# A change to a kernel

A Trainium2 kernel in raw Bass. Each change is traced through the code before it is run; then its result is given, and at the end why.

## The inputs

From the reference program:

~~~python
D_MODEL = 2048
BATCH = 1
SEQ = 256
DEPTH = 1
DEC_BATCH = 8
DEC_SEQ = 4
PAST_LEN = 2048
PAGE_SIZE = 128
GDN_HEADS = 8
GDN_DK = 128
GDN_DV = 128
GDN_CONV = 4
MLSTM_HEADS = 8
MLSTM_DK = 128
MLSTM_DV = 128
D_FF = 5632
FFN_CONV = 3
CHUNK = 64
EPS = 1e-6
GDN_QK = GDN_HEADS * GDN_DK
GDN_V = GDN_HEADS * GDN_DV
GDN_QKV = 2 * GDN_QK + GDN_V
ML_QK = MLSTM_HEADS * MLSTM_DK
ML_V = MLSTM_HEADS * MLSTM_DV
ML_QKV = 2 * ML_QK + ML_V
IN_SIZES = (GDN_QKV, GDN_V, GDN_HEADS, GDN_HEADS, ML_QKV, MLSTM_HEADS, MLSTM_HEADS, ML_V, D_MODEL, D_MODEL)
IN_COLS = sum(IN_SIZES)
kernel_name = 'hybrid_gdn_mlstm_convffn_step'
~~~

The reference program's inputs, by name, type and shape:

~~~text
x_prompt: float32 [1, 256, 2048]
x_sample: float32 [8, 4, 2048]
state_gdn_conv: float32 [1, 8, 3, 3072]
state_gdn_S: float32 [1, 8, 8, 128, 128]
state_ml_C: float32 [1, 8, 8, 128, 128]
state_ml_n: float32 [1, 8, 8, 128]
state_ml_m: float32 [1, 8, 8]
state_ffn_conv: float32 [1, 8, 2, 11264]
norm_mix_w: float32 [1, 2048]
w_in: float32 [1, 2048, 12320]
gdn_conv_w: float32 [1, 4, 3072]
gdn_A_log: float32 [1, 8]
gdn_dt_bias: float32 [1, 8]
gdn_norm_w: float32 [1, 128]
w_branch_a: float32 [1, 1024, 2048]
ml_b_i: float32 [1, 8]
ml_b_f: float32 [1, 8]
w_branch_b: float32 [1, 1024, 2048]
w_out: float32 [1, 2048, 2048]
norm_ffn_w: float32 [1, 2048]
w_up: float32 [1, 2048, 11264]
ffn_conv_w: float32 [1, 3, 11264]
w_down: float32 [1, 5632, 2048]
norm_final_w: float32 [2048]
~~~

## The kernel

This version passes the check below. Parts that the changes do not touch are left out, as marked.

~~~python
import concourse.bass as bass
from concourse import mybir
from concourse.alu_op_type import AluOpType as ALU
from contextlib import ExitStack
P = 128
F32 = mybir.dt.float32
F32R = mybir.dt.float32r
ACT = mybir.ActivationFunctionType
EPS = 1e-6
NEG = -1e30
SIG_MIN = -40.0
EXP_LN = "natural_log_exp_and_others"
# ... lines 13 to 19 left out
class Steps:
    def __init__(self, sem, names):
        self.sem, self.names, self.at = sem, names.split(), 0
        assert len(set(self.names)) == len(self.names)
    def done(self, name):
        assert self.names[self.at % len(self.names)] == name, (name, self.names[self.at % len(self.names)])
        self.at += 1
        return self.sem, 1
    def after(self, name, r=0):
        return self.sem, r * len(self.names) + self.names.index(name) + 1
    def before(self, r):
        return self.sem, r * len(self.names)
# ... lines 32 to 41 left out
def build(nc, a, o):
    D = a["w_in"].shape[1]
    KT = D // P
    TP = a["x_prompt"].shape[1]
    NB, L = a["x_sample"].shape[0], a["x_sample"].shape[1]
    TS = NB * L
    T = TP + TS
    CH = 128
    NCH = TP // CH
    H = a["state_gdn_S"].shape[2]
# ... lines 52 to 56 left out
    GW, FW = GPAD + TP + NB * GS, FPAD + TP + NB * FS
    GV, FV = GW - GPAD, FW - FPAD
# ... lines 59 to 67 left out
    QSCALE = float(P) ** -0.5
    PARTS = [(P, 0, 0), (P, P, 1), (TS, TP, 2)]
# ... lines 70 to 74 left out
    MR = 2 * T + TS + NB
# ... lines 76 to 83 left out
    m_scr = nc.dram_tensor("mlstm_rows", [H, MR], F32, kind="Internal").ap()
    q_gate, q_branch, q_out, q_ffn = 16, 24, 28, 32
# ... lines 86 to 92 stand in the diff
        end = nc.sbuf_usable_end
        top = (nc.sbuf_base + 31) // 32 * 32
        def size_of(shape):
# ... lines 96 to 99 left out
        class Region:
            def __init__(self, at, nbytes):
                self.at, self.end = at, at + nbytes
                assert self.end <= end, (self.end, end)
            def put(self, name, shape, dt=F32):
                n = size_of(shape)
                assert self.at + n <= self.end, (name, self.at + n - self.end)
                t = nc.alloc_sbuf_tensor_at(name, shape, dt, offset=self.at)
                self.at += n
                return t
# ... lines 110 to 112 left out
        b_gq = b_lo + 4 * 4 * P * 4
        n_gq = 37152
# ... lines 115 to 123 left out
        def tiles(name, at, n, dt=F32):
            return nc.alloc_sbuf_tensor_at(name, [P, n, T], dt, offset=at)
        zm = tiles("mqkvo", b_zm, 4 * H)
# ... lines 127 to 143 left out
        mx = Region(b_mx, end - b_mx)
        ident = mx.put("ident", [P, P])
        ones = mx.put("ones", [P, P])
        incl = mx.put("mask_chunk", [P, P])
# ... lines 148 to 153 stand in the diff
        wn = mx.put("norm_w", [P, 3, KT])
        wgn = mx.put("gdn_norm_w_t", [P, 1])
        eps = mx.put("eps_col", [P, 1])
# ... lines 157 to 165 left out
        s1 = Region(b_e, 2 * H * TB)
        g_row, m_row = s1.put("gdn_rows_sb", [H, 3, T]), s1.put("mlstm_rows_sb", [H, MR])
# ... lines 168 to 177 stand in the diff
        gq = [sx.put(f"gdn_qkv{i}", [P, 3, GW]) for i in range(2)]
        sg_at = sx.at
        sg = sx.put("sig", [P, 3 * GV + T])
        s6 = Region(sg_at, size_of([P, 3 * GV + T]))
        rn = s6.put("rn", [P, 2, T])
        sq = s6.put("sq", [P, 2, T])
        qkv = sx.put("qkv", [P, 3, T])
        grow = sx.put("gdn_rows_b", [P, 3, T])
        s2 = Region(sx.at, 4 * TB)
        dec, bd, nt0, psb = (sx.put(n, [P, T]) for n in ("decay", "beta_decay", "nt0", "p_sb"))
        cv = s2.put("conv_out", [P, 3 * GV])
# ... lines 189 to 204 stand in the diff
        ss = sy.put("S_sample", [P, NB, P])
        oldr = sy.put("gdn_old", [P, 3 * H, OLD])
        g_lrow = sy.put("gdn_last_rows", [NR, 3, P])
        s8 = Region(b_scr, n_scr)
        kw, vt = s8.put("kw", [P, 3, P]), s8.put("vt", [P, 3, P + 1])
# ... lines 210 to 215 stand in the diff
        ctn = s8.put("ct_n", [P, P + 1])
        cout = s8.put("C_prompt", [P, P])
# ... lines 218 to 224 stand in the diff
        u_out = s10.put("ffn_last_sel", [P, 8, FPAD * (1 + NB)])
        u_lrow = s10.put("ffn_last_rows", [FPAD * (1 + NB), 2, NG])
# ... lines 227 to 235 left out
        ps = ctx.enter_context(nc.psum_tensor("products", [P, 4, NG], F32))
        pm = ctx.enter_context(nc.psum_tensor("mixer", [P, 4, NG], F32))
        bo, bw, bu = pm[:, 3], ps[:, 2], ps[:, 3]
        def sem(name):
            return ctx.enter_context(nc.semaphore(name))
# ... lines 241 to 248 left out
        stored, ss_out, cs_out = sem("outputs_stored"), sem("S_stored"), sem("C_stored")
        lrow_out, y_out = sem("last_rows_stored"), sem("y_stored")
        st_a = Steps(sem("start_act"), "sq0 sq1 sq2 lnp lns expp exps " + " ".join(f"hi{f}" for f in range(KT)) + " smhi")
        st_d = Steps(sem("start_dve"), "xs0 xs1 xs2 cw nw ns old0 old1 old2 " + " ".join(f"lo{f}" for f in range(KT)) + " smlo")
# ... lines 253 to 280 stand in the diff
        vt_ones, uu_zero = sem("vt_ones_set"), sem("u_pads_zero")
        br_d = Steps(sem("branch_dve"), "s0 s1 lo0 lo1 s2 s3 lo2 lo3")
        ot_t = Steps(sem("out_pe"), "x0 x1 x2 x3")
# ... lines 284 to 304 left out
        def spaced(ap, step):
            return bass.AP(tensor=ap.tensor, offset=ap.offset, ap=list(ap.ap)[:-1] + [[step, NB], [1, L]])
        def one(t, i):
# ... lines 308 to 313 stand in the diff
            eng.nop(nofuse=True)
        def freed(g, m):
            return bank_free, 4 * g + (m + 5)
        def in_place(kind, i, m=3):
            return freed(QUAD_OF[kind, i], m)
# ... lines 319 to 331 left out
        def _(sp):
# ... lines 333 to 434 left out
        def _(pool):
            made = [0]
            def done(instruction):
                made[0] += 1
                instruction.then_inc(consts, 1)
                pool.wait_ge(consts, made[0])
            def keep(t, pattern, base, channel, fill=0.0, op=ALU.is_ge):
                done(pool.affine_select(out=t, in_=t, compare_op=op, fill=fill, base=base,
                                        pattern=pattern, channel_multiplier=channel))
# ... lines 444 to 459 left out
            for k in range(NLEV):
# ... lines 461 to 464 left out
                keep(half, [[-2 * s, P // (2 * s)], [0, s]], 0, 1)
                keep(half, [[2 * s, P // (2 * s)], [0, s]], s - 1, -1)
# ... lines 467 to 472 stand in the diff
                    pool.wait_ge(*prep_d.after("cv23", h - 2))
                    pool.wait_ge(*prep_a.after("c2", h - 2))
                    pool.wait_ge(*prep_p.after("lb", h - 2))
                old = oldr[:].rearrange("p (t h) n -> p h t n", h=H)[:, h]
# ... lines 477 to 483 stand in the diff
                    pool.wait_ge(*prep_t.after("last", h - 1))
                pool.tensor_copy(g_last[:, :, 0:GPAD], g[:, :, TP:TP + GPAD]).then_inc(*prep_p.done("la"))
# ... lines 486 to 492 left out
                pool.tensor_scalar(sg[:, 0:3 * GV], cv[:], SIG_MIN, None, ALU.max).then_inc(*prep_p.done("clamp"))
# ... lines 494 to 496 left out
                pool.tensor_tensor(z[:], z[:], sg[:, 3 * GV:], ALU.mult).then_inc(*prep_p.done("zz"))
# ... lines 498 to 500 left out
                pool.tensor_tensor(sq[:], qkv[:, 0:2], qkv[:, 0:2], ALU.mult).then_inc(*prep_p.done("sq"))
                pool.wait_ge(grow_in, 16 * (h + 1))
                if h >= 2:
                    pool.wait_ge(*scan_d.before(h - 1))
                    pool.wait_ge(*scan_p.before(h - 1))
# ... lines 506 to 513 stand in the diff
                pool.wait_ge(*scan_a.after("vn_s", h))
                if h:
                    pool.wait_ge(*scan_t.before(h))
                else:
# ... lines 518 to 525 stand in the diff
                pool.tensor_tensor(ss[:], ss[:], ec[:, NCH:].unsqueeze(2).to_broadcast([P, NB, P]), ALU.mult)\
                    .then_inc(*scan_p.done("sse"))
                yield 17
                pool.wait_ge(*scan_d.after("go", h))
# ... lines 530 to 540 stand in the diff
                                   ALU.mult).then_inc(*mp.done("cs"))
# ... lines 542 to 592 left out
        def _(act):
# ... lines 594 to 627 left out
            def gates_rows():
# ... lines 629 to 642 left out
                nc.scalar.activation(g_row[:, 2], sp_out[:, 1], ACT.Exp, scale=-1.0).then_inc(*gate_a.done("beta"))
                yield 12
# ... lines 645 to 650 stand in the diff
                yield 15
# ... lines 652 to 667 left out
            def evacuate(t):
                (kind, i), m = ORDER[t // 4], t % 4
                act.wait_ge(blocks, 4 * (t + 1))
                src = ps[:, t % 2, 0:T]
# ... lines 672 to 694 left out
                else:
# ... lines 696 to 698 left out
                    if m == 0 and i == 5:
                        for steps in (scan_d, scan_a, scan_p, scan_t):
                            act.wait_ge(*steps.before(H))
# ... lines 702 to 708 stand in the diff
                act.wait_ge(*old_p.before(h + 1))
                for steps in (prep_d, prep_p, prep_t):
                    act.wait_ge(*steps.before(h))
                for t in range(3):
                    nc.scalar.activation(cv[:, t * GV:(t + 1) * GV], g[:, t, 0:GV], ACT.Copy,
                                         scale=gcw[:, 0, t * H + h:t * H + h + 1]).then_inc(*prep_a.done(f"c{t}"))
# ... lines 715 to 739 left out
                act.wait_ge(*prep_a.after("rn1", h))
                nc.scalar.activation(rn[:], rn[:], ACT.Exp, scale=-0.5).then_inc(*prep_a.done("rn2"))
                yield 10
# ... lines 743 to 759 stand in the diff
                    if l == 1:
                        nc.scalar.activation(psb[0:TS, TP:T], pm[0:TS, 2, TP:T], ACT.Copy).then_inc(*prep_a.done("psb1s"))
                    nc.scalar.activation(psb[:, 0:TP], pm[:, 2, 0:TP], ACT.Copy).then_inc(*prep_a.done(f"psb{l}"))
# ... lines 763 to 765 left out
            def scan(h):
# ... lines 767 to 772 left out
                act.wait_ge(*scan_t.after("T1", h))
# ... lines 774 to 783 stand in the diff
                nc.scalar.activation(sqo[:], bo[:, 0:T], ACT.Square).then_inc(*scan_a.done("sqo"))
# ... lines 785 to 815 left out
            def mlstm(i):
                yield 0
                act.wait_ge(*md_.after("Ds", i))
                nc.scalar.activation(md[:, 0:TP + P], md[:, 0:TP + P], ACT.Exp).then_inc(*ma.done("d1"))
                nc.scalar.activation(md[0:TS, TP + P:], md[0:TS, TP + P:], ACT.Exp).then_inc(*ma.done("d2"))
# ... lines 821 to 832 stand in the diff
                    nc.scalar.activation(cts[:, 4 * half:4 * half + 4].rearrange("p b k -> p (b k)"), bank,
                                         ACT.Copy).then_inc(*ma.done(f"ct{half}"))
# ... lines 835 to 856 left out
                act.wait_ge(*md_.after("ho", i))
                nc.scalar.activation(one(mh_hi, i), mh[:], ACT.Copy).then_inc(*ma.done("hi"))
# ... lines 859 to 865 stand in the diff
                if slot and slot % 4 == 0:
# ... lines 867 to 896 left out
            with act.Fori(0, 4) as i:
# ... lines 898 to 901 left out
                def evacuate(m, done):
                    act.wait_ge(*freed(i + g_out, m))
                    nc.scalar.activation(one(f_hi, 4 * i + m), one(x2, 4 * i + m), ACT.Copy,
                                         scale=wn[:, 1, bass.ds(4 * i + m, 1)]).then_inc(*ot_a.done(f"hi{m}"))
# ... lines 906 to 913 left out
            for c, n in enumerate(CHUNKS):
                def up(i, tail_next):
                    r = i + g0
                    def tap(dst, m, name, offset):
                        act.wait_ge(*freed(2 * i + (g + (offset > 0)), m))
                        nc.scalar.activation(dst[:, m], uu[:, m, 0:FV], ACT.Copy,
                                             scale=fcw[:, 0, bass.ds(4 * r + (m + offset), 1)]).then_inc(*up_a.done(f"{name}{m}"))
# ... lines 921 to 970 left out
        def _(dve):
            tt, tc, ts, stt = nc.vector.tensor_tensor, nc.vector.tensor_copy, nc.vector.tensor_scalar, nc.vector.scalar_tensor_tensor
# ... lines 973 to 985 left out
            nc.vector.tensor_copy(n_s[:].rearrange("p b h -> p (b h)"), pm[:, 0, 256:256 + NB * H]).then_inc(*st_d.done("ns"))
# ... lines 987 to 998 left out
            def g(name, instruction):
                instruction.then_inc(*gate_d.done(name))
                step(gate_d, name)
# ... lines 1002 to 1009 left out
            def gates_rows():
# ... lines 1011 to 1043 left out
                g("gl2", tt(seqd(e_row[:]), seqd(G)[..., L - 1:].to_broadcast([H, NB, L]), seqd(G), ALU.subtract))
                yield 15
# ... lines 1046 to 1052 stand in the diff
                g("b1", tc(b_row[:, 0:CH], cum[1][:, 1, 0:CH]))
                g("b2", ts(b_row[:, CH:TP], cum[1][:, 1, CH:TP], cum[1][:, 1, CH - 1:CH], None, ALU.add))
# ... lines 1055 to 1061 left out
                cm_p, cm_s = cmx[0][:], cmx[1][:]
# ... lines 1063 to 1078 left out
                yield 26
                g("sw1", ts(cm_p[:, 0:TP], c_row[:, 0:TP], mxl[:, 0:1], None, ALU.subtract))
# ... lines 1081 to 1094 stand in the diff
                    if then:
                        step(prep_d, name, h)
# ... lines 1097 to 1113 left out
                cv3, sg3 = cv[:].rearrange("p (t g) -> p t g", t=3), sg[:, 0:3 * GV].rearrange("p (t g) -> p t g", t=3)
# ... lines 1115 to 1141 left out
                def part(t, n, cc):
# ... lines 1143 to 1172 left out
                yield 24
                dve.wait_ge(*prep_t.after("xx6", h))
# ... lines 1175 to 1181 stand in the diff
                dve.wait_ge(*scan_t.after("u0", h))
                dve.wait_ge(ss_out, 32 * h)
# ... lines 1184 to 1192 left out
                d("rs", stt(r_s[:], bw[0:TS, 3 * P:], nbeta[0:TS, 2, h:h + 1], bv[0:TS, 2], ALU.mult, ALU.add))
                yield 16
# ... lines 1195 to 1204 stand in the diff
                yield 19
                dve.wait_ge(*scan_a.after("hi", h))
# ... lines 1207 to 1214 left out
            def mlstm(i):
                def d(name, instruction):
                    instruction.then_inc(*md_.done(name))
# ... lines 1218 to 1256 left out
                dve.wait_ge(*ma.after("so3", i))
                d("ho", tt(mh[:], mh[:], so[:], ALU.mult))
# ... lines 1259 to 1267 stand in the diff
            front(dve, lambda slot: split_lo(0, slot + 3, 4),
                  [Lane(0, gates_rows())] + [Lane(PREP_AT[h], prepare(h)) for h in range(H)]
# ... lines 1270 to 1316 left out
            for c, n in enumerate(CHUNKS):
# ... lines 1318 to 1378 left out
                else:
                    for i in range(4):
                        at = 4 * n * i
# ... lines 1382 to 1389 left out
        def _(pe):
            mm = nc.tensor.matmul
            def turn(out, in_, n):
                return nc.tensor.transpose(out, in_, ident[0:n, 0:n])
# ... lines 1394 to 1414 left out
            def gates_rows():
                yield 2
                pe.wait_ge(*st_d.after("smlo"))
                for k in range(KT):
                    last = product(pm[:, 3, 0:T], sm_hi[:, k], sm_lo[:, k], h_hi[:, k], h_lo[:, k], k == 0, k == KT - 1)
# ... lines 1420 to 1439 stand in the diff
                pe.wait_ge(*prep_d.before(h))
                for t in range(3):
# ... lines 1442 to 1446 left out
                for t in range(2):
                    last = mm(pm[:, t, 0:T], ones[:], sq[:, t], start=True, stop=True)
                last.then_inc(*prep_t.done("norm"))
# ... lines 1450 to 1456 stand in the diff
                    pe.wait_ge(*gate_d.after("nbB"))
                for n, t0, c in PARTS:
                    cc = slice(t0, t0 + n)
# ... lines 1460 to 1466 stand in the diff
                last.then_inc(*prep_t.done("kq"))
                yield 12
                pe.wait_ge(*prep_d.after("xt2", h))
                for n, t0, c in PARTS:
# ... lines 1471 to 1483 stand in the diff
                        cc = slice(t0, t0 + n)
                        last = mm(pm[0:n, 2, cc], nt[0:n, cc], xx[0:n, 0, cc], start=True, stop=True)
# ... lines 1486 to 1488 left out
                    for n, t0, c in parts:
                        cc = slice(t0, t0 + n)
# ... lines 1491 to 1501 left out
                for c in range(NCH):
                    last = mm(pm[0:64, 1, 64 * c:64 * c + 64], psb[64:P, 64 * c:64 * c + 64], xx[64:P, 1, P * c + 64:P * c + P],
# ... lines 1504 to 1510 stand in the diff
                pe.wait_ge(*scan_d.before(h))
                pe.wait_ge(*scan_a.before(h))
# ... lines 1513 to 1524 left out
                mm(bw[:, 2 * P:3 * P], xx[:, 1, c1], rr[:], start=True, stop=True).then_inc(*scan_t.done("T1"))
                yield 6
# ... lines 1527 to 1533 stand in the diff
                mm(bo[:, c1], S[:], qe[:, c1], start=True, stop=False)
# ... lines 1535 to 1563 stand in the diff
                if i == 0:
# ... lines 1565 to 1575 stand in the diff
                mm(pm[0:TS, 2, TP + P:MS], k_t[:, TP:T], q_t[:, TP:T], start=True, stop=True).then_inc(*mt.done("kq"))
                yield 1
                pe.wait_ge(cs_in, 16 * (i + 1))
                for half, bank in enumerate((pm[:, 3], bw)):
                    for b in range(4):
                        last = turn(bank[:, b * P:(b + 1) * P], cs[i % 2][:, 4 * half + b], P)
# ... lines 1582 to 1588 stand in the diff
                    last = mm(pm[:, bank, P:TP], lhs[1], mpt[:, TP:TP + P], start=False, stop=True)
                last.then_inc(*mt.done("num"))
# ... lines 1591 to 1597 left out
                for b in range(NB):
                    cc = slice(b * L, b * L + L)
# ... lines 1600 to 1603 left out
                pe.wait_ge(*md_.after("ns2", i))
# ... lines 1605 to 1613 stand in the diff
                if j == 0:
                    pe.wait_ge(bank_free, t + 3)
                pe.wait_ge(lo_ready, slot + 1)
                for k in range(4):
                    kk = 4 * j + k
# ... lines 1619 to 1623 left out
            def column_tile(q, b0, n, bank, free, x_hi, x_lo, ring, mixer=None, stages=0, b_all=0, n_all=16, x_last=None):
                pe.wait_ge(bank_free, free)
                for j in range(n):
# ... lines 1627 to 1629 left out
                    hi, lo = ring_slot(whi, whi2, b0 + j, ring), ring_slot(wlo, wlo2, b0 + j, ring)
                    for k in range(4):
                        kk = 4 * j + k
# ... lines 1633 to 1648 left out
            with pe.Fori(0, 4) as i:
                for u in range(4):
                    x_hi, x_lo = ((go_hi, go_lo), (mh_hi, mh_lo))[u % 2]
                    pe.wait_ge(bank_free, 8 * i + (4 * g_branch + 2 * u + 2))
                    for j in range(4):
                        pe.wait_ge(lo_ready, 16 * (i + q_branch) + (4 * u + j + 1))
                        for k in range(4):
                            kk = 2 * j + k // 2
# ... lines 1657 to 1737 left out
    one = lambda n: (1, x[0]) + arrays[n].shape[2:]
# ... lines 1739 to 1744 left out
~~~

## The check

Each version is built for the chip and then run in the instruction-level simulator with its race detector on. The run must end, and the outputs must be finite and agree with the reference within bounds. A version can fail by a data race, a semaphore race, a deadlock, NaN or inf, wrong values, a read of memory that it has not written, or a refusal by the build. The simulator fills memory that was never written with NaN and refuses most reads of bytes that still belong to an earlier tile.

## Change 1, to the kernel above

~~~diff
--- before.py
+++ after.py
@@ -86,7 +86,7 @@
     g_gate, g_branch, g_out, g_ffn = 16, 24, 32, 36
     assert len(ORDER) == q_branch
     CHUNKS = [4, 4, 3]
-    N_CONST = 5 + 4 * 2 - 1 + 4 * 6 + 3 + 1
+    N_CONST = 5 + 4 * 2 - 1 + 4 * 6 + 3 + 1 + 9 + 5
     N_STORED, N_GROW, N_LROW = 4, 2 * H, 2 * H + 4 * sum(CHUNKS)
     ctx = ExitStack()
     with ctx:
@@ -148,6 +148,7 @@
         incl_s = mx.put("mask_seq", [TS, TS])
         lev = mx.put("mask_level", [P, NLEV, P])
         seq = mx.put("seq_of", [TS, NB])
+        seq2, seq4 = mx.put("seq_of_pair", [P, 2]), mx.put("seq_of_four", [2 * TS, 4])
         gcw = mx.put("gdn_conv_w_t", [P, GC, 3 * H])
         cols = mx.put("token_cols", [P, 5, 3, H])
         nbeta = mx.put("minus_beta", [P, 3, H])
@@ -168,10 +169,11 @@
         sp_in, sp_out = s1.put("sp_in", [H, 3, T]), s1.put("sp_out", [H, 3, T])
         c_row, e_row = s1.put("c_row", [H, T]), s1.put("e_row", [H, T])
         b_row, mmx = s1.put("b_row", [H, T]), s1.put("m_max", [H, T])
-        s1b = Region(b_gq + n_gq - 4224, 4224)
+        s1b = Region(b_gq + n_gq - 1376, 1376)
         mxl, m_new, f_row = s1b.put("m_last", [H, 1 + NB]), s1b.put("m_new", [H, 1 + NB]), s1b.put("b_last", [H, 1 + NB])
         ig = s1b.put("ig", [H, T])
         s1c = Region(b_zm + 24 * TB, 8 * TB)
+        e4, sw4 = s1c.put("e_sample_4", [H, P]), s1c.put("sw_sample_4", [H, P])
         cum = [s1c.put(f"cum{i}", [H, 2, T]) for i in range(2)]
         cmx = [s1c.put(f"cum_max{i}", [H, T]) for i in range(2)]
         sx, sy = Region(b_gq, n_gq), Region(b_scr, n_scr)
@@ -189,16 +191,19 @@
         at_, nt1 = bd, dec
         handed = []
         for par, reg in enumerate((sx, sy)):
-            qe, ke, pt = (reg.put(f"{n}_{par}", [P, T]) for n in ("qe", "ke", "pt"))
+            kq = reg.put(f"ke_qe_{par}", [P, 2, T])
+            ke, qe, pt = kq[:, 0], kq[:, 1], reg.put(f"pt_{par}", [P, T])
             kg, bv = (reg.put(f"{n}_{par}", [P, 3, P]) for n in ("kg", "bv"))
             xx = reg.put(f"x_xt_{par}", [P, 2, T])
             ec = reg.put(f"eg_last_{par}", [P, NCH + NB])
-            handed.append((qe, ke, pt, kg, bv, xx, ec))
-        vnm = sx.put("v_new_by_seq", [TS, NB, P])
+            x4 = reg.put(f"xt_sample_{par}", [TS, P])
+            handed.append((x4, kq, qe, ke, pt, kg, bv, xx, ec))
+        k4 = sx.put("k_sample_4", [P, P])
+        vnm = sx.put("v_new_by_seq", [2 * TS, 4, P])
         zt = [sy.put(f"z{i}", [P, T]) for i in range(3)]
         S, rr = sy.put("S", [P, P]), sy.put("resid", [P, P])
         vn = [sy.put(f"v_new{i}", [P, P]) for i in range(2)]
-        ks_s, r_s, vn_s = sy.put("ks_sample", [P, TS]), sy.put("resid_s", [TS, P]), sy.put("v_new_s", [TS, P])
+        ks_s, r_s, vn_s = sy.put("ks_sample", [P, 2, TS]), sy.put("resid_s", [TS, P]), sy.put("v_new_s", [P, P])
         gout, rso = sy.put("gdn_out", [P, T]), sy.put("rs_o", [P, T])
         sqo = rso
         g_last = sy.put("gdn_last_cols", [P, 3, NR])
@@ -210,6 +215,7 @@
         md = s8.put("m_decay", [P, MS])
         mpt = md
         mrow = s8.put("mlstm_rows_b", [P, MR])
+        kv4 = s8.put("kv_sample_4", [P, 2, P])
         qw, prd = s8.put("qw", [P, TS]), s8.put("qw_n", [P, TS])
         so = s8.put("sig_o", [P, T])
         dn, mh = s8.put("den", [P, T]), s8.put("mh", [P, T])
@@ -218,7 +224,7 @@
         cs = [s8.put(f"C_sample{i}", [P, NB, P]) for i in range(2)]
         cts_at = s8.at
         cts = s8.put("Ct_sample", [P, NB, P])
-        km = nc.alloc_sbuf_tensor_at("kw_by_seq", [TS, NB, P], F32, offset=cts_at)
+        km = nc.alloc_sbuf_tensor_at("kw_by_seq", [P, 2, P], F32, offset=cts_at)
         s10 = Region(b_scr, n_scr)
         xg = s10.put("x_group", [P, 3, NG])
         st_rows = s10.put("ffn_old_rows", [NB * FPAD, 2, NG])
@@ -253,28 +259,28 @@
         st_t = Steps(sem("start_pe"), "consts old " + " ".join(f"x{f}" for f in range(KT)) + " small")
         LEVELS = range(1, NLEV)
         old_p = Steps(sem("gdn_old_pool"), "put")
-        prep_a = Steps(sem("prep_act"), "c0 c1 c2 lr sg1 sg2 sg3 d1 d2 rn1 rn2 kg0 kg1 kg2 x0a x0b psb1s "
+        prep_a = Steps(sem("prep_act"), "c0 c1 c2 lr sg1 sg2 sg3 d1 d2 rn1 rn2 kg0 kg1 x0a x0b kg2 psb1s "
                        + " ".join(f"psb{l}" for l in LEVELS) + " psb6")
         prep_d = Steps(sem("prep_dve"), " ".join(f"cv{t}{j}" for j in range(1, GC) for t in range(3))
                        + " clampz qkv1 qkv2 d0 d1 d2 bd1 bd2 k q ke qe bv0 bv1 bv2 at1 at2 n0a n0b xt1 xt2 pt1 pt2 n1a n1b xx1s "
                        + " ".join(f"xx{l} n{l + 1}" for l in LEVELS[:-1]) + " xx5 xx6")
-        prep_p = Steps(sem("prep_pool"), "la lb clamp zz sq ec1 ec2")
-        prep_t = Steps(sem("prep_pe"), "last norm tr kk kq x0 " + " ".join(f"p{l} xx{l}" for l in LEVELS) + " p6 xx6")
+        prep_p = Steps(sem("prep_pool"), "la lb clamp zz sq ec1 ec2 k4 x4")
+        prep_t = Steps(sem("prep_pe"), "last norm tr kk kq x0 trs " + " ".join(f"p{l} xx{l}" for l in LEVELS) + " p6 xx6")
         scan_a = Steps(sem("scan_act"), "vn0 vn1 ks_s vn_s sqo rs1 rs2 hi")
         scan_d = Steps(sem("scan_dve"), "S0 R1 S1 rs go ss1 ss2 lo")
         scan_p = Steps(sem("scan_pool"), "vnm sse goz")
         scan_t = Steps(sem("scan_pe"), "T0 u0 k1 T1 ksS u1 trS TS oS nrm Ss1 Ss2")
-        ma = Steps(sem("mlstm_act"), "d1 d2 kw0 kw1 kw2 v0 v1 ct0 ct1 so1 so2 so3 abs cp hi")
-        md_ = Steps(sem("mlstm_dve"), "so D0 D0b D1 Ds pt1 pt2 qw prs C0 np ns ns2 mx rc h ho cs1 cs2 lo")
-        mp = Steps(sem("mlstm_pool"), "km cs")
+        ma = Steps(sem("mlstm_act"), "d1 d2 kw0 kw1 kw2 v0 ct0 ct1 so1 so2 so3 abs cp hi")
+        md_ = Steps(sem("mlstm_dve"), "so D0 D0b D1 Ds pt1 pt2 qw prs C0 np ns ns2 mx rc h ho cs1 cs2 cs3 cs4 lo")
+        mp = Steps(sem("mlstm_pool"), "kv4 km cs")
         mt = Steps(sem("mlstm_pe"), "ktr vtr kq ct0 ct1 num ns so cp C")
-        gate_a = Steps(sem("gates_act"), "expA abs exp ln beta eG er wi emt fw sw")
+        gate_a = Steps(sem("gates_act"), "expA abs exp ln beta eG er4 er wi emt fw sw")
         DOUBLE = range(7)
         gate_d = Steps(sem("gates_dve"), "ga gb mf mi sp g lf "
                        + " ".join(f"s{k}a s{k}b" + (f" s{k}c s{k}d" if k < 2 else "") for k in DOUBLE)
-                       + " G1 G2 gl1 gl2 colsA colsB nbA nbB b1 b2 b3 c "
+                       + " G1 G2 gl1 gl2 colsA colsB colsE nbA nbB b1 b2 b3 c "
                        + " ".join(f"x{k}a x{k}b" + (f" x{k}c x{k}d" if k < 2 else "") for k in DOUBLE)
-                       + " cm2 z0 mm1 mm2 bl1 bl2 ml1 ml2 mnew negmx wi1 emt fw sw1 sw2 ksc colsC colsD")
+                       + " cm2 z0 mm1 mm2 bl1 bl2 ml1 ml2 mnew negmx wi1 emt fw sw1 sw2 ksc4 ksc colsC colsD colsF")
         gate_t = Steps(sem("gates_pe"), "cols cols2")
         no_t, no_a = Steps(sem("n_pe"), "tr"), Steps(sem("n_act"), "s p")
         br_a = Steps(sem("branch_act"), "sa0 sa1 sb0 sb1 hi0 hi1 sa2 sa3 sb2 sb3 hi2 hi3")
@@ -308,6 +314,10 @@
             return t[:, bass.ds(i, 1)].rearrange("p a t -> p (a t)")
         def m_tiles(i):
             return (zm[:, i + s * H] for s in range(4))
+        def fourfold(ap):
+            return ap.unsqueeze(1).to_broadcast([ap.shape[0], P // TS, TS])
+        def in_four(ap):
+            return ap.rearrange("p (r t) -> p r t", t=TS)
         def to_all(rows, i, n):
             return bass.AP(tensor=rows.tensor, offset=rows.offset + i * n, ap=[[0, P], [1, n]])
         def apart(eng):
@@ -467,6 +477,12 @@
             done(pool.memset(seq[:], 1.0))
             keep(seq[:], [[-L, NB]], 0, 1)
             keep(seq[:], [[L, NB]], L - 1, -1)
+            for t, n in ((seq2, 2), (seq4, 4)):
+                done(pool.memset(t[:], 1.0))
+                for r in range(NB // n):
+                    part = t[r * TS:(r + 1) * TS]
+                    keep(part, [[-L, n]], -n * L * r, 1)
+                    keep(part, [[L, n]], n * L * r + L - 1, -1)
             assert made[0] == N_CONST
             def put_old(h):
                 if h >= 2:
@@ -477,7 +493,7 @@
                 pool.tensor_copy(seqs3(gq[h % 2][:, :, GPAD + TP:], GS, 0, GPAD),
                                  old.rearrange("p t (b s) -> p t b s", s=GPAD)).then_inc(*old_p.done("put"))
             def prepare(h):
-                ec, g, z = handed[h % 2][-1], gq[h % 2], zt[h % 3]
+                x4, xx, ec, g, z = handed[h % 2][0], *handed[h % 2][-2:], gq[h % 2], zt[h % 3]
                 yield 0
                 pool.wait_ge(*in_place("g", h))
                 if h:
@@ -506,8 +522,17 @@
                 pool.tensor_copy(ec[:, 0:NCH].unsqueeze(2), seqs(grow[:, 1, 0:TP], CH, CH - 1, CH)).then_inc(*prep_p.done("ec1"))
                 pool.tensor_copy(ec[:, NCH:].unsqueeze(2), seqs(grow[:, 1, TP:T], L, L - 1, L)).then_inc(*prep_p.done("ec2"))
                 yield 10
+                pool.wait_ge(*prep_d.after("k", h))
+                if h:
+                    pool.wait_ge(*prep_t.after("trs", h - 1))
+                pool.tensor_copy(in_four(k4[:]), fourfold(qkv[:, 1, TP:T])).then_inc(*prep_p.done("k4"))
                 if 2 <= h + 1 < H:
                     put_old(h + 1)
+                yield 15
+                pool.wait_ge(*prep_d.after("xx1s", h))
+                if h >= 2:
+                    pool.wait_ge(*scan_t.before(h - 1))
+                pool.tensor_copy(in_four(x4[:]), fourfold(xx[0:TS, 1, TP:T])).then_inc(*prep_p.done("x4"))
             def scan(h):
                 ec = handed[h % 2][-1]
                 yield 11
@@ -518,8 +543,8 @@
                     for steps in (gate_d, gate_a, gate_t):
                         pool.wait_ge(*steps.before(1))
                     pool.wait_ge(stored, 32)
-                pool.tensor_tensor(vnm[:], vn_s[:].unsqueeze(1).to_broadcast([TS, NB, P]),
-                                   seq[:].unsqueeze(2).to_broadcast([TS, NB, P]), ALU.mult).then_inc(*scan_p.done("vnm"))
+                pool.tensor_tensor(vnm[:], vn_s[0:2 * TS].unsqueeze(1).to_broadcast([2 * TS, 4, P]),
+                                   seq4[:].unsqueeze(2).to_broadcast([2 * TS, 4, P]), ALU.mult).then_inc(*scan_p.done("vnm"))
                 yield 13
                 pool.wait_ge(*scan_t.after("oS", h))
                 pool.wait_ge(*prep_p.after("ec2", h))
@@ -530,11 +555,23 @@
                 apart(pool)
                 pool.tensor_tensor(gout[:], gout[:], zt[h % 3][:], ALU.mult).then_inc(*scan_p.done("goz"))
             def mlstm(i):
+                yield -2
+                if i:
+                    pool.wait_ge(*mt.after("vtr", i - 1))
+                else:
+                    for steps in (prep_d, prep_a, prep_t, scan_d, scan_a, scan_t):
+                        pool.wait_ge(*steps.before(H))
+                    pool.wait_ge(ss_out, 32 * H)
+                    pool.wait_ge(lrow_out, 32 * H)
+                pool.wait_ge(*in_place("m", i))
+                kv = zm[:].rearrange("p (s h) t -> p h s t", h=H)[:, i, 1:3, TP:T]
+                pool.tensor_copy(kv4[:].rearrange("p s (r t) -> p s r t", t=TS),
+                                 kv.unsqueeze(2).to_broadcast([P, 2, P // TS, TS])).then_inc(*mp.done("kv4"))
                 yield 5
                 pool.wait_ge(*mt.after("so", i))
                 pool.wait_ge(*ma.after("kw2", i))
-                pool.tensor_tensor(km[:], kw[0:TS, 2].unsqueeze(1).to_broadcast([TS, NB, P]),
-                                   seq[:].unsqueeze(2).to_broadcast([TS, NB, P]), ALU.mult).then_inc(*mp.done("km"))
+                pool.tensor_tensor(km[:], kw[:, 2].unsqueeze(1).to_broadcast([P, 2, P]),
+                                   seq2[:].unsqueeze(2).to_broadcast([P, 2, P]), ALU.mult).then_inc(*mp.done("km"))
                 pool.wait_ge(mrow_in, 16 * (i + 1))
                 c = cs[i % 2]
                 pool.tensor_tensor(c[:], c[:], mrow[:, 2 * T + TS:].unsqueeze(2).to_broadcast([P, NB, P]),
@@ -645,6 +682,8 @@
                 act.wait_ge(*gate_d.after("G2"))
                 nc.scalar.activation(g_row[:, 1], g_row[:, 0], ACT.Exp).then_inc(*gate_a.done("eG"))
                 act.wait_ge(*gate_d.after("gl2"))
+                nc.scalar.activation(in_four(e4[:]), fourfold(e_row[:, TP:T]), ACT.Exp).then_inc(*gate_a.done("er4"))
+                act.wait_ge(*gate_a.after("er4"))
                 nc.scalar.activation(e_row[:], e_row[:], ACT.Exp).then_inc(*gate_a.done("er"))
                 act.wait_ge(*gate_a.after("eG"))
                 act.dma_start(g_scr, g_row[:].rearrange("h r t -> h (r t)")).then_inc(grow_out, 16)
@@ -702,7 +741,7 @@
                     to = one(gates, 4 * i + m)
                 nc.scalar.activation(to, src, ACT.Copy).then_inc(bank_free, 1)
             def prepare(h):
-                qe, ke, pt, kg, bv, xx, ec = handed[h % 2]
+                x4, kq, qe, ke, pt, kg, bv, xx, ec = handed[h % 2]
                 g = gq[h % 2]
                 yield 0
                 act.wait_ge(*in_place("g", h))
@@ -743,17 +782,17 @@
                 act.wait_ge(*prep_t.after("tr", h))
                 if h >= 2:
                     act.wait_ge(*scan_t.before(h - 1))
-                for n, _, c in PARTS:
-                    nc.scalar.activation(kg[0:n, c], pm[0:n, 0, c * P:(c + 1) * P], ACT.Copy,
-                                         scale=cols[0:n, 2, c, h:h + 1]).then_inc(*prep_a.done(f"kg{c}"))
+                for c in range(2):
+                    nc.scalar.activation(kg[:, c], pm[:, 0, c * P:(c + 1) * P], ACT.Copy, scale=cols[:, 2, c, h:h + 1]).then_inc(*prep_a.done(f"kg{c}"))
                 yield 12
                 if h + 1 < H:
                     act.wait_ge(*prep_d.after("qe", h))
                     act.wait_ge(*prep_p.after("ec2", h))
                     act.dma_start(grow[:].rearrange("p r t -> p (r t)"), to_all(g_scr, h + 1, 3 * T)).then_inc(grow_in, 16)
-                act.wait_ge(*prep_t.after("x0", h))
+                act.wait_ge(*prep_t.after("trs", h))
                 nc.scalar.activation(xx[:, 0, 0:TP], pm[:, 1, 0:TP], ACT.Copy).then_inc(*prep_a.done("x0a"))
                 nc.scalar.activation(xx[0:TS, 0, TP:T], pm[0:TS, 1, TP:T], ACT.Copy).then_inc(*prep_a.done("x0b"))
+                nc.scalar.activation(kg[:, 2], pm[:, 1, 3 * P:], ACT.Copy, scale=cols[:, 2, 2, h:h + 1]).then_inc(*prep_a.done("kg2"))
                 for l in LEVELS:
                     yield 2 * l + 11
                     act.wait_ge(*prep_t.after(f"p{l}", h))
@@ -774,10 +813,11 @@
                 nc.scalar.activation(vn[1][:], bw[:, 2 * P:3 * P], ACT.Copy).then_inc(*scan_a.done("vn1"))
                 yield 6
                 act.wait_ge(*scan_t.after("ksS", h))
-                nc.scalar.activation(ks_s[:], bu[:, 2 * P:2 * P + TS], ACT.Copy).then_inc(*scan_a.done("ks_s"))
+                nc.scalar.activation(ks_s[:].rearrange("p r (b t) -> p r b t", t=L),
+                                     bu[:, 2 * P:2 * P + 2 * TS].rearrange("p (b r t) -> p r b t", r=2, t=L), ACT.Copy).then_inc(*scan_a.done("ks_s"))
                 yield 10
                 act.wait_ge(*scan_t.after("TS", h))
-                nc.scalar.activation(vn_s[:], bu[0:TS, 2 * P + TS:3 * P + TS], ACT.Copy).then_inc(*scan_a.done("vn_s"))
+                nc.scalar.activation(vn_s[:], bu[:, 2 * P + 2 * TS:3 * P + 2 * TS], ACT.Copy).then_inc(*scan_a.done("vn_s"))
                 yield 13
                 act.wait_ge(*scan_t.after("oS", h))
                 act.wait_ge(*scan_d.before(h))
@@ -821,12 +861,10 @@
                 yield 1
                 act.wait_ge(*mt.after("ktr", i))
                 act.wait_ge(*mp.before(i))
-                for n, _, c in PARTS:
-                    nc.scalar.activation(kw[0:n, c], pm[0:n, 0, c * P:(c + 1) * P], ACT.Copy,
-                                         scale=cols[0:n, 4, c, i:i + 1]).then_inc(*ma.done(f"kw{c}"))
+                for c in range(3):
+                    nc.scalar.activation(kw[:, c], pm[:, 0, c * P:(c + 1) * P], ACT.Copy, scale=cols[:, 4, c, i:i + 1]).then_inc(*ma.done(f"kw{c}"))
                 act.wait_ge(*mt.after("vtr", i))
-                nc.scalar.activation(vt[:, 0:2, 0:P], pm[:, 1, 0:2 * P].rearrange("p (c n) -> p c n", c=2), ACT.Copy).then_inc(*ma.done("v0"))
-                nc.scalar.activation(vt[0:TS, 2, 0:P], pm[0:TS, 1, 2 * P:3 * P], ACT.Copy).then_inc(*ma.done("v1"))
+                nc.scalar.activation(vt[:, :, 0:P], pm[:, 1, 0:3 * P].rearrange("p (c n) -> p c n", c=3), ACT.Copy).then_inc(*ma.done("v0"))
                 yield 2
                 for half, bank in enumerate((pm[:, 3], bw)):
                     act.wait_ge(*mt.after(f"ct{half}", i))
@@ -859,7 +897,7 @@
                 yield 10
                 act.wait_ge(*ma.after("cp", i))
                 act.dma_start(o["p_C"][0, 0][i], cout[:]).then_inc(cs_out, 16)
-                act.wait_ge(*md_.after("cs2", i))
+                act.wait_ge(*md_.after("cs4", i))
                 act.dma_start(o["s_C"][0][:, i].rearrange("b v k -> v b k"), cs[i % 2][:]).then_inc(cs_out, 16)
             def weights(slot):
                 split_hi(0, slot + 3, 4)
@@ -1046,7 +1084,8 @@
                 dve.wait_ge(*gate_t.after("cols"))
                 col_view = pm[:, 2, 0:9 * H].rearrange("p (q c h) -> p q c h", q=3, c=3)
                 g("colsA", tc(cols[:, 0:3, 0:2], col_view[:, :, 0:2]))
-                g("colsB", tc(cols[0:TS, 0:3, 2], col_view[0:TS, :, 2]))
+                g("colsB", tc(cols[0:TS, 0:2, 2], col_view[0:TS, 0:2, 2]))
+                g("colsE", tc(cols[:, 2, 2], col_view[:, 2, 2]))
                 g("nbA", ts(nbeta[:, 0:2], cols[:, 1, 0:2], -1.0, None, ALU.mult))
                 g("nbB", ts(nbeta[0:TS, 2], cols[0:TS, 1, 2], -1.0, None, ALU.mult))
                 yield 16
@@ -1081,14 +1120,16 @@
                 g("sw2", tt(seqd(cm_p), seqd(c_row[:]), at_seq(mxl), ALU.subtract))
                 yield 29
                 dve.wait_ge(*gate_a.after("sw"))
+                g("ksc4", ts(in_four(sw4[:]), fourfold(cm_p[:, TP:T]), QSCALE, None, ALU.mult))
                 g("ksc", ts(cm_p, cm_p, QSCALE, None, ALU.mult))
                 yield 32
                 dve.wait_ge(*gate_t.after("cols2"))
                 col_view = pm[:, 3, 0:6 * H].rearrange("p (q c h) -> p q c h", q=2, c=3)
                 g("colsC", tc(cols[:, 3:5, 0:2], col_view[:, :, 0:2]))
-                g("colsD", tc(cols[0:TS, 3:5, 2], col_view[0:TS, :, 2]))
+                g("colsD", tc(cols[0:TS, 3, 2], col_view[0:TS, 0, 2]))
+                g("colsF", tc(cols[:, 4, 2], col_view[:, 1, 2]))
             def prepare(h):
-                qe, ke, pt, kg, bv, xx, ec = handed[h % 2]
+                x4, kq, qe, ke, pt, kg, bv, xx, ec = handed[h % 2]
                 q_, k_, v_ = (qkv[:, t] for t in range(3))
                 def d(name, instruction, then=False):
                     instruction.then_inc(*prep_d.done(name))
@@ -1175,7 +1216,7 @@
                 d("xx6", ts(xx[0:64, 1, 0:TP].rearrange("p (c t) -> p c t", c=2)[:, :, 64:],
                             pm[0:64, 1, 0:P].rearrange("p (c t) -> p c t", c=2), -1.0, None, ALU.mult))
             def scan(h):
-                qe, ke, pt, kg, bv, xx, ec = handed[h % 2]
+                x4, kq, qe, ke, pt, kg, bv, xx, ec = handed[h % 2]
                 def d(name, instruction):
                     instruction.then_inc(*scan_d.done(name))
                 yield 1
@@ -1195,10 +1236,9 @@
                 dve.wait_ge(*scan_a.after("rs2", h))
                 dve.wait_ge(*scan_a.before(h))
                 d("go", stt(gout[:], bo[:, 0:T], wgn[:], rso[:], ALU.mult, ALU.mult))
-                dve.wait_ge(*scan_p.after("sse", h))
-                for k, bank, at in ((0, bu, 16), (1, bw, 18)):
-                    if k:
-                        yield at
+                for k, bank, at in ((0, bu, 18), (1, bw, 18)):
+                    yield at
+                    dve.wait_ge(*scan_p.after("sse", h))
                     dve.wait_ge(*scan_t.after(f"Ss{k + 1}", h))
                     half = ss[:, 4 * k:4 * k + 4].rearrange("p b v -> p (b v)")
                     d(f"ss{k + 1}", tt(half, half, bank, ALU.add))
@@ -1259,9 +1299,9 @@
                 yield 8
                 dve.wait_ge(*mt.after("C", i))
                 dve.wait_ge(*mp.after("cs", i))
-                for k, bank in enumerate((pm[:, 3], bw)):
-                    half = cs[i % 2][:, 4 * k:4 * k + 4].rearrange("p b v -> p (b v)")
-                    d(f"cs{k + 1}", tt(half, half, bank, ALU.add))
+                for k, bank in enumerate((pm[:, 3], bw, pm[:, 2], pm[:, 1])):
+                    pair = cs[i % 2][:, 2 * k:2 * k + 2].rearrange("p b v -> p (b v)")
+                    d(f"cs{k + 1}", tt(pair, pair, bank[:, 0:2 * P], ALU.add))
                 yield 9
                 dve.wait_ge(*ma.after("hi", i))
                 d("lo", tt(one(mh_lo, i), mh[:], one(mh_hi, i).bitcast(F32), ALU.subtract))
@@ -1420,20 +1460,22 @@
                 last.then_inc(*st_t.done("small"))
                 yield 14
                 pe.wait_ge(consts, N_CONST)
-                def columns(bank, rows):
+                def columns(bank, rows, last_4):
                     for q, t in enumerate(rows):
                         for n, t0, c in PARTS:
-                            at0 = (3 * q + c) * H
-                            last = turn(bank[0:n, at0:at0 + H], t[:, t0:t0 + n], H)
+                            at0, in_ = (3 * q + c) * H, t[:, t0:t0 + n]
+                            if c == 2 and q == len(rows) - 1:
+                                n, in_ = P, last_4
+                            last = turn(bank[0:n, at0:at0 + H], in_, H)
                     return last
                 pe.wait_ge(*gate_d.after("gl2"))
                 pe.wait_ge(*gate_a.after("er"))
-                columns(pm[:, 2], (g_row[:, 0], g_row[:, 2], e_row[:])).then_inc(*gate_t.done("cols"))
+                columns(pm[:, 2], (g_row[:, 0], g_row[:, 2], e_row[:]), e4[:]).then_inc(*gate_t.done("cols"))
                 yield 31
                 pe.wait_ge(*gate_d.after("ksc"))
-                columns(pm[:, 3], (c_row[:], cmx[0][:])).then_inc(*gate_t.done("cols2"))
+                columns(pm[:, 3], (c_row[:], cmx[0][:]), sw4[:]).then_inc(*gate_t.done("cols2"))
             def prepare(h):
-                qe, ke, pt, kg, bv, xx, ec = handed[h % 2]
+                x4, kq, qe, ke, pt, kg, bv, xx, ec = handed[h % 2]
                 q_, k_, v_ = (qkv[:, t] for t in range(3))
                 yield 1
                 pe.wait_ge(*prep_p.after("lb", h))
@@ -1450,7 +1492,7 @@
                 yield 10
                 pe.wait_ge(*prep_d.after("q", h))
                 for t, src in ((0, k_), (1, v_)):
-                    for n, t0, c in PARTS:
+                    for n, t0, c in PARTS[:2 + t]:
                         last = turn(pm[0:n, t, c * P:(c + 1) * P], src[:, t0:t0 + n], P)
                 last.then_inc(*prep_t.done("tr"))
                 if h == 0:
@@ -1460,7 +1502,7 @@
                     last = mm(pm[0:n, 2, cc], k_[:, cc], k_[:, cc], start=True, stop=True)
                 last.then_inc(*prep_t.done("kk"))
                 yield 11
-                pe.wait_ge(*prep_a.after("kg2", h))
+                pe.wait_ge(*prep_a.after("kg1", h))
                 for n, t0, c in PARTS:
                     cc = slice(t0, t0 + n)
                     last = mm(pm[0:n, 0, cc], k_[:, cc], q_[:, cc], start=True, stop=True)
@@ -1471,13 +1513,15 @@
                     cc = slice(t0, t0 + n)
                     last = turn(pm[0:n, 1, cc], xx[0:n, 1, cc], n)
                 last.then_inc(*prep_t.done("x0"))
+                pe.wait_ge(*prep_p.after("k4", h))
+                turn(pm[:, 1, 3 * P:], k4[:], P).then_inc(*prep_t.done("trs"))
                 for l in LEVELS:
                     yield 2 * l + 11
                     nt = (nt0, nt1)[l % 2]
                     parts = PARTS if l == 1 else PARTS[:2]
                     if l == 1:
                         pe.wait_ge(*prep_d.after("n1b", h))
-                        pe.wait_ge(*prep_a.after("x0b", h))
+                        pe.wait_ge(*prep_a.after("kg2", h))
                     else:
                         pe.wait_ge(*prep_d.after(f"n{l}", h))
                     for n, t0, c in parts:
@@ -1504,7 +1548,7 @@
                               start=True, stop=True)
                 last.then_inc(*prep_t.done("xx6"))
             def scan(h):
-                qe, ke, pt, kg, bv, xx, ec = handed[h % 2]
+                x4, kq, qe, ke, pt, kg, bv, xx, ec = handed[h % 2]
                 c0, c1 = slice(0, P), slice(P, TP)
                 yield 0
                 pe.wait_ge(*prep_d.after("xx6", h))
@@ -1527,7 +1571,7 @@
                 pe.wait_ge(ss_in, 16 * (h + 1))
                 for b in range(NB):
                     cc = slice(TP + b * L, TP + b * L + L)
-                    last = mm(bu[:, 2 * P + b * L:2 * P + (b + 1) * L], ss[:, b], ke[:, cc], start=True, stop=True)
+                    last = mm(bu[:, 2 * P + 2 * b * L:2 * P + 2 * (b + 1) * L], ss[:, b], kq[:, :, cc], start=True, stop=True)
                 last.then_inc(*scan_t.done("ksS"))
                 yield 7
                 pe.wait_ge(*scan_a.after("ks_s", h))
@@ -1535,29 +1579,24 @@
                 mm(bo[:, c1], vn[1][:], pt[:, c1], start=False, stop=True)
                 mm(bu[:, P:2 * P], kg[:, 1], vn[1][:], start=True, stop=True).then_inc(*scan_t.done("u1"))
                 yield 8
-                turn(bw[0:TS, 3 * P:], ks_s[:], P).then_inc(*scan_t.done("trS"))
+                turn(bw[0:TS, 3 * P:], ks_s[:, 0], P).then_inc(*scan_t.done("trS"))
                 yield 10
                 pe.wait_ge(*scan_d.after("rs", h))
-                mm(bu[0:TS, 2 * P + TS:3 * P + TS], xx[0:TS, 1, TP:T], r_s[:], start=True, stop=True).then_inc(*scan_t.done("TS"))
+                pe.wait_ge(*prep_p.after("x4", h))
+                mm(bu[:, 2 * P + 2 * TS:3 * P + 2 * TS], x4[:], r_s[:], start=True, stop=True).then_inc(*scan_t.done("TS"))
                 yield 12
                 pe.wait_ge(*scan_a.after("vn_s", h))
-                mm(bo[:, TP:T], vn_s[:], pt[0:TS, TP:T], start=True, stop=False)
-                for b in range(NB):
-                    cc = slice(TP + b * L, TP + b * L + L)
-                    last = mm(bo[:, cc], ss[:, b], qe[:, cc], start=False, stop=b == NB - 1)
-                last.then_inc(*scan_t.done("oS"))
+                mm(bo[:, TP:T], vn_s[0:TS], pt[0:TS, TP:T], start=True, stop=False)
+                mm(bo[:, TP:T], ident[:], ks_s[:, 1], start=False, stop=True).then_inc(*scan_t.done("oS"))
                 yield 14
                 pe.wait_ge(*scan_a.after("sqo", h))
                 mm(bw[:, 0:T], ones[:], sqo[:], start=True, stop=True).then_inc(*scan_t.done("nrm"))
-                yield 15
+                yield 17
                 pe.wait_ge(*scan_p.after("vnm", h))
-                def sample_update(half, bank):
-                    mm(bank, kg[0:TS, 2], vnm[:, 4 * half:4 * half + 4].rearrange("p b v -> p (b v)"),
-                       start=True, stop=True).then_inc(*scan_t.done(f"Ss{half + 1}"))
-                sample_update(0, bu)
-                yield 17
                 pe.wait_ge(*scan_a.after("rs1", h))
-                sample_update(1, bw)
+                for k, bank in enumerate((bu, bw)):
+                    r = slice(k * TS, (k + 1) * TS)
+                    mm(bank, kg[r, 2], vnm[r].rearrange("p b v -> p (b v)"), start=True, stop=True).then_inc(*scan_t.done(f"Ss{k + 1}"))
             def mlstm(i):
                 q_t, k_t, v_t = (one(zm, s * H + i) for s in range(3))
                 yield 0
@@ -1565,11 +1604,12 @@
                     for steps in (prep_d, prep_a, scan_d, scan_a, scan_p):
                         pe.wait_ge(*steps.before(H))
                 pe.wait_ge(*in_place("m", i))
+                pe.wait_ge(*mp.after("kv4", i))
                 pe.wait_ge(*md_.before(i))
                 pe.wait_ge(*ma.before(i))
                 for src, bank, name in ((k_t, 0, "ktr"), (v_t, 1, "vtr")):
-                    for n, t0, c in PARTS:
-                        last = turn(pm[0:n, bank, c * P:(c + 1) * P], src[:, t0:t0 + n], P)
+                    for c, in_ in enumerate((src[:, 0:P], src[:, P:TP], kv4[:, bank])):
+                        last = turn(pm[:, bank, c * P:(c + 1) * P], in_, P)
                     last.then_inc(*mt.done(name))
                 mm(pm[:, 2, 0:TP], k_t[:, 0:P], q_t[:, 0:TP], start=True, stop=True)
                 mm(pm[:, 2, TP:TP + P], k_t[:, P:TP], q_t[:, P:TP], start=True, stop=True)
@@ -1582,7 +1622,7 @@
                     last.then_inc(*mt.done(f"ct{half}"))
                 yield 3
                 pe.wait_ge(vt_ones, 1)
-                pe.wait_ge(*ma.after("v1", i))
+                pe.wait_ge(*ma.after("v0", i))
                 pe.wait_ge(*md_.after("pt2", i))
                 for bank, lhs in ((0, (vt[:, 0, 0:P], vt[:, 1, 0:P])), (1, (ones[:], ones[:]))):
                     mm(pm[:, bank, 0:TP], lhs[0], mpt[:, 0:TP], start=True, stop=False)
@@ -1605,9 +1645,10 @@
                 turn(bu[:, 2 * P:3 * P], ctn[:, 0:P], P).then_inc(*mt.done("cp"))
                 yield 7
                 pe.wait_ge(*mp.after("km", i))
-                for half, bank in enumerate((pm[:, 3], bw)):
-                    last = mm(bank, vt[0:TS, 2, 0:P], km[:, 4 * half:4 * half + 4].rearrange("p b k -> p (b k)"),
-                              start=True, stop=True)
+                pe.wait_ge(*ma.after("abs", i))
+                for k, bank in enumerate((pm[:, 3], bw, pm[:, 2], pm[:, 1])):
+                    r = slice(k * TS, (k + 1) * TS)
+                    last = mm(bank[:, 0:2 * P], vt[r, 2, 0:P], km[r].rearrange("p b k -> p (b k)"), start=True, stop=True)
                 last.then_inc(*mt.done("C"))
             def weights(slot):
                 t, j = slot // 4, slot % 4
~~~

### Trace

1. Hunks in order (TP = 256, TS = 32, T = 288, H = NB = 8, L = 4).
- `N_CONST` grows by 9 + 5.
- New SBUF: `seq2`, `seq4`, `e4`, `sw4`, `x4`, `k4`, `kv4`; `kq` joins `ke` and `qe`; `vnm` [64,4,P], `ks_s` [P,2,TS], `vn_s` [P,P], `km` [P,2,P]; `s1b` shrinks to 1376 bytes.
- Step lists gain `k4 x4 trs kv4 er4 colsE ksc4 colsF cs3 cs4`, lose `v1`, move `kg2`.
- Helpers `fourfold`, `in_four`.
- Pool: masks, copies `k4`, `x4`, `kv4`, new `vnm`, `km`.
- ACT: `er4`; `kg2` from `pm[:, 1, 3P:]`; interleaved `ks_s`; 128-partition `vn_s`, `kw`, `vt`.
- DVE: `colsE`, `ksc4`, `colsF`; `ss1` moved; four `cs` adds.
- PE: fourfold `columns`, `trs`, `ksS`, `TS`, `oS`, `Ss1`/`Ss2` back to back, four `C` matmuls.

2. Constants. `seq2`: 1 memset + 4 × 2 keeps = 9. `seq4`: 1 + 2 × 2 = 5. The assert `made[0] == N_CONST` holds. Each mask instruction is followed by a wait in `done`. With the channel counted from the slice start, as in `seq`, the condition for `seq2`, r = 1 is p − 4j − 8 ≥ 0 and 4j + 11 − p ≥ 0: tokens 8..11 for j = 0, sequence 2r + j. For r = 3 it gives sequences 6, 7. Slices start at partitions 0, 32, 64, 96.

3. Space. `s1b` holds three [H,9] tiles (36 bytes; 64 if padded to 32) and `ig` (1152): 1344 ≤ 1376. `sx` per partition: `gq` GW = 3 + 256 + 56 = 315 if GS = 7, 3780 → 3808 × 2 = 7616; `sg` (936 + 288) × 4 = 4896; `qkv`, `grow` 6912; four [P,T] 4608; handed 2304 + 1152 + 3072 + 2304 + 64 = 8896. Sum 32928. New: `x4` 512, `k4` 512, `vnm` 2048 (was 4096): 36000 ≤ 37152. `s1b` starts at 37152 − 1376 = 35776; `vnm` spans 33952..36000 and overlaps it, `k4` (33440..33952) and `x4` do not. The first `vnm` write waits for `gate_d`, `gate_a`, `gate_t` `.before(1)` and `stored`, which closes the overlap. `size_of` and the totals of `sy`, `s8`, `mx`, `s1c` are left out; growth is about 1 KiB each.

4. Step order per engine. ACT: `kg0 kg1 x0a x0b kg2` matches the code. PE: `x0 trs` matches. Pool: `ec2 k4 x4`, `kv4 km cs`. DVE `go ss1 ss2 lo`: yields 18, 18, 19. All agree with the lists.

5. `k4`. Write waits `prep_d k`(h) and `trs`(h−1), the previous reader. Can the next head overwrite `qkv` while Pool still reads it? DVE and ACT start of h+1 sits behind `prep_p.before(h+1)` on ACT (c0..c2), which the `cv` chain and `qkv1` follow. Covered by that wait.

6. `trs` into `pm[:, 1, 384:512]`, bank 1. Earlier readers of bank 1 (`bv*` on DVE) precede `xt2`, which PE waits for before `x0`. ACT now waits `trs` before `x0a`, so its reads do not overlap the PE write. Later PE writes at level 1 wait `kg2`. Does DVE read bank 1 alongside ACT's `kg2`? `xx1s`, `xx1` come after PE level 1, hence after `kg2`. `kg[:, 2]` against scan h−2: ACT waited `scan_t.before(h − 1)`.

7. `cols`. `colsE` writes `cols[:, 2, 2]` on 128 partitions from the transposed `e4`; `colsF` does the same for index 4 from `sw4`. `er4` precedes the in-place `er` with a wait; `ksc4` is stepped by `g`. PE waits `er` and `ksc`, later counts on the same semaphores. `e4`, `sw4` have their own bytes in `s1c`.

8. `x4`. Written after `xx1s`(h); levels above 1 use `PARTS[:2]`, so the sample block is final. Reader `TS` waits `x4`(h). Deadlock question: Pool's `x4` at yield 15 of prepare(h) needs PE level 1 at yields 13 and 14, and Pool's `sse` at yield 13 of scan needs `oS` at 12; both point to an earlier slot. The lane offsets are left out.

9. Scan, `bu` layout. `ksS` b = 0 writes columns 256..264, b = 7 writes 312..320, in order (r, t); ACT's view `(b r t) -> r b t` undoes that, so `ks_s[:, 0]` is Sᵀke and `ks_s[:, 1]` is Sᵀqe. `TS` writes 320..448 < 512. `oS` adds `ident`ᵀ · `ks_s[:, 1]` onto the start=True matmul in the same columns; PE waited `ks_s` at yield 7. `vnm` uses `vn_s[0:64]`, two copies; `Ss1` covers sequences 0..3, `Ss2` 4..7, matching DVE's halves.

10. `ss` against `sse`. The last PE reader of `ss` is now `ksS`, before `oS`, which Pool waits for. Closed.

11. `Ss1`, `Ss2` are row tiles 0 and 32 issued together, into `bu` = ps bank 3 and `bw` = ps bank 2. The Trainium skill, "PSUM — Partial Sum Buffer", forbids different row tiles in one bank; these banks differ. `bw` readers: `rs1` is waited. `bu` readers: `vn_s` before `oS`; DVE `S1` precedes `rs`, waited at yield 10. DVE reads `bu` after `Ss1` while `Ss2` writes another bank. `nrm` (full tile) into `bw` has completed, since `rs1` follows it.

12. mLSTM `kv4`. For i = 0 it waits the GDN steps on DVE, ACT and PE, `ss_out`, `lrow_out`; Pool's own `goz` precedes DVE `lo` through ACT `hi`, inside `scan_d.before(H)`. For i > 0 it waits `vtr`(i−1), its last reader. `mp.before(i)` = 3i keeps its meaning. In Pool order `kv4`(i+1) at −2 needs only `vtr`(i) and the projection; PE's `ktr`(i+1) needs `md_.before(i+1)`, including `cs4`(i), which needs Pool `cs`(i) at yield 5; `kv4`(i+1) does not wait for `ktr`(i+1), so no cycle among printed lines.

13. `C` matmuls: row tiles 0, 32, 64, 96 into pm3, ps2, pm2, pm1, four banks; lhsT and rhs share start partitions, and the Trainium skill, "TensorE: Matmul & The Clock Gate", lists 0/32/64/96 as tile positions. New targets: pm1 holds the denominator, read by ACT `abs`, now waited. pm2 held `kq`, read by `pt1`, `pt2`, waited at yield 3; PE's `so`, another use of pm1, lies in omitted lines; PE waits `ns2` before `cp`, which covers DVE steps through `ns2`. `mx` follows `abs` and `h` reads the numerator in bank 0, which `C` does not write. Pair k holds sequences 2k, 2k+1, matching `seq2`. DVE reads all four after `C`; the next head's PE waits `md_.before`. `km` aliases `cts` on all partitions now; Pool waits `so`, the last listed PE step before it.

14. Weighing. No printed line shows a fault. The riskiest new access is the `C` write into `pm[:, 1]` and `pm[:, 2]`, closed by `pe.wait_ge(*ma.after("abs", i))` and the `ns2` wait; next come the partition-96 row tile and the unformed space totals. The forecast is a pass, with a race in the omitted mLSTM lines or a build refusal as the residual risks.

Verdict before the run: it passes the check (chance of passing: 57 in 100).

### Result

The version passed the check. It also gave the right result on a Trainium2 chip.

## Why change 1 passed

A near version failed with a data race:

~~~text
PsumBankConflict: PSUM bank conflict (core 0): PE WRITE(products) and the earlier PE WRITE(products) both use PSUM bank 3, partitions 0-31, and nothing orders them: the earlier instruction is PE instruction #986 and engine PE is only synchronized with PE instructions through #971. PSUM collision: two Tensor Engine matmuls from different row tiles (stationary operands at SBUF partitions 0 and 32, tiling mode 32x128) write the same PSUM bank quadrant (partitions 0-127 and 0-127) without ordering. The PE array runs different row tiles of one tiling mode concurrently; on trn2 this is NRT error 1004 (PSUM_COLLISION) at 4 or more fp32 columns per matmul and silently wrong sums at 1-2 columns.
[cut]
~~~

From that version to this one (the hunks that bear on the fault; 3 others are left out):

~~~diff
--- before.py
+++ after.py
@@ -199,6 +199,6 @@
             x4 = reg.put(f"xt_sample_{par}", [TS, P])
             handed.append((x4, kq, qe, ke, pt, kg, bv, xx, ec))
-        vnm = sx.put("v_new_by_seq", [P, 2, P])
         k4 = sx.put("k_sample_4", [P, P])
+        vnm = sx.put("v_new_by_seq", [2 * TS, 4, P])
         zt = [sy.put(f"z{i}", [P, T]) for i in range(3)]
         S, rr = sy.put("S", [P, P]), sy.put("resid", [P, P])
@@ -543,6 +544,6 @@
                         pool.wait_ge(*steps.before(1))
                     pool.wait_ge(stored, 32)
-                pool.tensor_tensor(vnm[:], vn_s[:].unsqueeze(1).to_broadcast([P, 2, P]),
-                                   seq2[:].unsqueeze(2).to_broadcast([P, 2, P]), ALU.mult).then_inc(*scan_p.done("vnm"))
+                pool.tensor_tensor(vnm[:], vn_s[0:2 * TS].unsqueeze(1).to_broadcast([2 * TS, 4, P]),
+                                   seq4[:].unsqueeze(2).to_broadcast([2 * TS, 4, P]), ALU.mult).then_inc(*scan_p.done("vnm"))
                 yield 13
                 pool.wait_ge(*scan_t.after("oS", h))
@@ -1594,11 +1595,7 @@
                 pe.wait_ge(*scan_p.after("vnm", h))
                 pe.wait_ge(*scan_a.after("rs1", h))
-                for half in range(2):
-                    for k, bank in enumerate((bu, bw)):
-                        r = slice((2 * k + half) * TS, (2 * k + half + 1) * TS)
-                        last = mm(bank[:, 2 * P * half:2 * P * (half + 1)], kg[r, 2], vnm[r].rearrange("p b v -> p (b v)"),
-                                  start=True, stop=True)
-                        if half:
-                            last.then_inc(*scan_t.done(f"Ss{k + 1}"))
+                for k, bank in enumerate((bu, bw)):
+                    r = slice(k * TS, (k + 1) * TS)
+                    mm(bank, kg[r, 2], vnm[r].rearrange("p b v -> p (b v)"), start=True, stop=True).then_inc(*scan_t.done(f"Ss{k + 1}"))
             def mlstm(i):
                 q_t, k_t, v_t = (one(zm, s * H + i) for s in range(3))
~~~

The most fragile place is the sample-state update at the end of PE `scan`, where matmuls take operands from 32-partition slices and run back to back. The rule comes from the Trainium skill, "PSUM — Partial Sum Buffer", and the message agrees: TensorE writes from different row tiles of one tiling mode must not share a bank × quadrant unless something orders them, and PE queue order alone does not.

The near version looped `r = slice((2 * k + half) * TS, ...)` into `bank[:, 2 * P * half:...]`. `bu` (`ps[:, 3]`) got row tiles 0 and 32, and `bw` got 64 and 96. The message names bank 3 of `products` and stationary operands at partitions 0 and 32, so #986 is likely the `half = 0` write into `bu`. Disjoint columns did not help.

The passing version keeps one row tile per bank: `r = slice(k * TS, (k + 1) * TS)` sends tile 0 to `bu` and tile 32 to `bw`, each filling 4 × 128 = 512 columns. That needs `vnm` as `[2 * TS, 4, P]` and the `seq4` mask (1 + 2 × 2 = 5 more constants). The mLSTM `C` update obeys the same rule with four banks for four tiles. The chip run confirmed the result.

The trace in hindsight. Step 11 decided it: row tiles 0 and 32 go to different banks; step 13 applied the same rule to `C`. One remark in step 3 is false: growth is not about 1 KiB in each region, since by the diff `mx` gains only `seq2` and `seq4` (8 + 16 bytes a partition before padding) and `sy` gains 640 bytes (`x4` 512, `ks_s` 128); this did not bear on the result. Some steps rested on left-out lines or guesses: step 3 (GS = 7, `size_of` padding, unformed `sy`, `s8`, `mx`, `s1c` totals), step 5 (the `cv` chain before `qkv1`), step 6 (`bv*` as the readers of bank 1), step 8 (lane offsets), step 13 (`abs` reading `pm[:, 1]`, `h` reading bank 0, `so` as last reader of `cts`). The pass settles the space totals, the partition-96 row tile and the reuse of `pm[:, 1]` and `pm[:, 2]`.

To carry over. When a change splits a matmul into 32-partition row tiles issued back to back, list each tile's start partition against its PSUM bank: two row tiles of one tiling mode writing the same bank × quadrant collide even at disjoint columns, unless a wait or an explicit drain orders them.
